# A change to a kernel

A Trainium2 kernel in Tile for eight cores. Each change is traced through the code before it is run; then its result is given, and at the end why.

## The inputs

From the reference program:

~~~python
D_MODEL = 1024
BATCH = 1
SEQ = 1024
DEPTH = 2
D_MIX = D_MODEL
GLA_HEADS = 4
GLA_WIDTH = D_MIX // 2
GLA_DV = GLA_WIDTH // GLA_HEADS
GLA_DK = GLA_DV // 2
GLA_LOWRANK = 16
GLA_TAU = 16.0
GLA_CHUNK = 64
DIL_HEADS = 4
DIL_WIDTH = D_MIX - GLA_WIDTH
DIL_HD = DIL_WIDTH // DIL_HEADS
DIL_PATTERNS = ((128, 1), (512, 4), (2048, 16))
ROPE_THETA = 10000.0
EPS = 1e-6
IN_SIZES = (GLA_HEADS * GLA_DK, GLA_HEADS * GLA_DK, GLA_WIDTH, GLA_WIDTH, GLA_LOWRANK,
            DIL_WIDTH, DIL_WIDTH, DIL_WIDTH, DIL_WIDTH)
IN_COLS = sum(IN_SIZES)
kernel_name = "hybrid_gla_dilated_parallel_heads"
_drawn_inputs = setup_float32
def setup_float32(seed: int = 0) -> dict:
    key = jax.random.key(0)
    ks = jax.random.split(key, 14)
    f = jnp.float32
    nrm = lambda k, shape, s: jax.random.normal(k, shape, f) * s
    return {
        "x": nrm(ks[0], (BATCH, SEQ, D_MODEL), 1.0),
        "c": nrm(ks[1], (BATCH, D_MODEL), 1.0),
        "w_ada": nrm(ks[2], (DEPTH, D_MODEL, 3 * D_MODEL), D_MODEL ** -0.5),
        "b_ada": nrm(ks[3], (DEPTH, 3 * D_MODEL), 0.02),
        "g_pre": 1.0 + nrm(ks[4], (DEPTH, D_MODEL), 0.02),
        "w_in": nrm(ks[5], (DEPTH, D_MODEL, IN_COLS), D_MODEL ** -0.5),
        "w_gate_up": nrm(ks[6], (DEPTH, GLA_LOWRANK, GLA_HEADS * GLA_DK), GLA_LOWRANK ** -0.5),
        "b_gate_up": nrm(ks[7], (DEPTH, GLA_HEADS * GLA_DK), 0.1),
        "g_gla": 1.0 + nrm(ks[8], (DEPTH, GLA_WIDTH), 0.02),
        "g_dil": 1.0 + nrm(ks[9], (DEPTH, DIL_WIDTH), 0.02),
        "w_out": nrm(ks[10], (DEPTH, D_MIX, D_MODEL), D_MIX ** -0.5),
        "g_post": 1.0 + nrm(ks[11], (DEPTH, D_MODEL), 0.02),
    }
def setup_float32(seed=0):
    import zlib
    import numpy as np
    out = dict(_drawn_inputs(seed))
    spreads = {}
    factors = {'g_gla': 4.886, 'g_dil': 5.12, 'g_post': 3.809}
    for name, (base, spread) in spreads.items():
        noise = np.random.default_rng([zlib.crc32(name.encode()), seed]).standard_normal(out[name].shape)
        drawn = base * np.exp(spread * noise) if base else spread * noise
        out[name] = __import__('jax').numpy.asarray(drawn.astype(out[name].dtype))
    for name, factor in factors.items():
        out[name] = (out[name] * factor).astype(out[name].dtype)
    return out
def setup_inputs():
    return {k: jnp.asarray(v).astype(jnp.bfloat16) for k, v in setup_float32(0).items()}
~~~

## The kernel

This version passes the check below.

~~~python
import contextlib
import numpy as np
import ml_dtypes
import concourse.bass as bass
from concourse import mybir
from concourse.libnrt import PhysicalAddress
from concourse.replica_groups import get_dma_mask_from_physical, get_hbm_peer, logical_to_physical_core_id
BF = mybir.dt.bfloat16
F32 = mybir.dt.float32
ACT = mybir.ActivationFunctionType
ALU = mybir.AluOpType
AX = mybir.AxisListType
GROUPS = [list(range(8))]
EPS = 1e-6
NEG = -1e30
def input_shard_spec():
    r8 = ("core_a", "core_b", "hbm")
    return {
        "x": (None, r8, None),
        "w_ada": (None, None, r8),
        "b_ada": (None, r8),
    }
def make_tables():
    n = np.arange(128)
    u, tm = n // 64, n % 64
    same = u[:, None] == u[None, :]
    le = tm[:, None] <= tm[None, :]
    tb = (same & le) / 16.0
    te = (same & ~le) / 16.0
    ind = np.stack([(u == 0), (u == 1)], 1) / 16.0
    amask = (same & le).astype(np.float32)
    ident = np.eye(128)
    rot = np.zeros((128, 128))
    for m in range(64):
        rot[m + 64, m] = -1.0
        rot[m, m + 64] = 1.0
    ones = np.ones((128, 128))
    mean = np.full((128, 128), 1.0 / 128.0)
    q = np.arange(128)[:, None]
    k = np.arange(128)[None, :]
    own_add, own_c = [], []
    for dl in (3, 2, 1, 0):
        d = 128 * dl + q - k
        c = ((d >= 0) & (d <= 64)).astype(int) + ((d >= 0) & (d <= 256) & (d % 2 == 0)) + ((d >= 0) & (d % 8 == 0))
        own_add.append(np.where(c > 0, 0.0, NEG))
        own_c.append(c.T.astype(np.float32))
    own_c += [np.ones((128, 128)), np.ones((128, 128))]
    oth = []
    for s in range(2):
        row = []
        for dl in (1, 0):
            dist = 2 * (128 * dl + q - k) + 2 * s - 1
            row.append(np.where((dist >= 0) & (dist <= 128), 0.0, NEG))
        oth.append(np.concatenate(own_add + row, 1))
    cst = np.concatenate([tb, -tb, te, ind, amask, ident, rot, ones, mean] + own_c, 1)
    f = 10000.0 ** (-np.arange(0, 128, 2, dtype=np.float64) / 128.0)
    cs = np.zeros((2, 128, 1024))
    for par in range(2):
        ang = np.concatenate([f, f])[:, None] * (2 * np.arange(512) + par)[None, :]
        cs[par, :, :512] = np.cos(ang)
        cs[par, :, 512:] = np.sin(ang)
    b = ml_dtypes.bfloat16
    return cst.astype(b), np.stack(oth, 0).astype(b), cs.astype(b)
O_TB, O_NB, O_TE, O_IND = 0, 128, 256, 384
O_AM = 386
O_ID = O_AM + 128
O_ROT = O_ID + 128
O_ONE = O_ROT + 128
O_MEAN = O_ONE + 128
O_C = O_MEAN + 128
O_END = O_C + 768
def kernel(tc, ins, outs):
    nc = tc.nc
    x_d, out_d = ins["x"], outs[0]
    cst_np, oth_np, cs_np = make_tables()
    idn_d = nc.inline_tensor(np.eye(128).astype(ml_dtypes.bfloat16), name="idn_tab")
    cst_d = nc.inline_tensor(cst_np, name="cst_tab")
    oth_d = nc.inline_tensor(oth_np, name="oth_tab")
    cs_d = nc.inline_tensor(cs_np, name="cs_tab")
    flag_d = nc.inline_tensor(np.stack([np.zeros((128, 1)), np.ones((128, 1))]).astype(np.float32), name="flag_tab")
    pid = nc.partition_id()
    s_ = pid % 2
    h_ = pid // 2
    half_ = pid // 4
    with contextlib.ExitStack() as es:
        es.enter_context(tc.manual_schedule(engines={mybir.EngineType.PE, mybir.EngineType.SP}))
        es.enter_context(nc.allow_low_precision("bf16 compute"))
        es.enter_context(nc.allow_non_contiguous_dma("small vectors"))
        P1 = es.enter_context(tc.sbuf_pool(name="p1", bufs=1))
        P2 = es.enter_context(tc.sbuf_pool(name="p2", bufs=1))
        P3 = es.enter_context(tc.sbuf_pool(name="p3", bufs=2))
        PB = es.enter_context(tc.psum_pool(name="pb", bufs=2))
        PS = es.enter_context(tc.psum_pool(name="ps", bufs=4))
        def ps(dt=F32):
            return PS.tile([128, 512 if dt == F32 else 1024], dt, name="bank")
        def ps2():
            return PB.tile([128, 1024], F32, name="wide")
        nc.scalar.preload_act_table_set("natural_log_exp_and_others")
        modT = [P1.tile([128, 8, 3], F32, name=f"modT{l}") for l in range(2)]
        hP = [[P1.tile([128, 2, 8, 128], BF, name=f"hP{l}_{i}") for i in range(4)] for l in range(2)]
        stR = [P1.tile([64, 8, 128], BF, name=f"stR{l}") for l in range(2)]
        rg = [P1.tile([128, 8, 128], BF, name=f"rg{l}") for l in range(2)]
        rd = [P1.tile([128, 8, 64], BF, name=f"rd{l}") for l in range(2)]
        kX = [P1.tile([128, 512], BF, name=f"kX{l}") for l in range(2)]
        vX = [P1.tile([128, 4, 128], BF, name=f"vX{l}") for l in range(2)]
        fin = [P1.tile([128, 7, 256], BF, name=f"fin{i}") for i in range(4)]
        for i in range(4):
            nc.gpsimd.memset(fin[i][:].rearrange("p r f -> p (r f)").bitcast(F32), 0.0)
        shared = [t[:] for t in (modT + hP[0] + hP[1] + stR + rg + rd + fin + kX + vX)]
        xb = P1.tile([128, 1024], BF, name="xb")
        vecC = P1.tile([8, 128], BF, name="vecC")
        vecA = P1.tile([22, 128], BF, name="vecA")
        vecB = P1.tile([20, 128], BF, name="vecB")
        idn = P1.tile([128, 128], BF, name="idn")
        wa = [P1.tile([128, 8, 384], BF, name=f"wa{l}", tag="wa") for l in range(2)]
        cst = P1.tile([128, O_END], BF, name="cst")
        csr = P1.tile([128, 1024], BF, name="csr")
        mk = P1.tile([128, 768], BF, name="mk")
        flag = P1.tile([128, 1], F32, name="flag")
        W = [{nm: P1.tile([128, 8, 320 if nm == "G" else 128], BF, name=f"W{nm}{l}") for nm in "GKQzZV"} for l in range(2)]
        wlr = [P1.tile([128, 8, 16], BF, name=f"wlr{l}") for l in range(2)]
        wup = [P1.tile([16, 64], BF, name=f"wup{l}") for l in range(2)]
        bgz = [P1.tile([128, 64], BF, name=f"bgz{l}") for l in range(2)]
        wo = [[P1.tile([128, 4, 1024], BF, name=f"wo{l}_{i}", tag=f"wo{i}") for i in range(2)] for l in range(2)]
        gate_t = [P1.tile([128, 4], BF, name=f"gate_t{l}") for l in range(5)]
        epst = P1.tile([128, 1], F32, name="epst")
        nc.vector.memset(epst[:], EPS)
        warm = P1.tile([128, 512], BF, name="warm")
        nc.vector.memset(warm[:], 0.0)
        zero8 = P1.tile([64, 8], F32, name="zero8")
        nc.vector.memset(zero8[:], 0.0)
        dd = P1.tile([64, 9], F32, name="dd")
        nc.vector.memset(dd[:, 0:1], 1.0)
        kend = P1.tile([128, 4, 2, 64], BF, name="kend")
        nc.gpsimd.memset(kend[:], 0.0)
        dz = P1.tile([64, 64, 8], F32, name="dz")
        nc.gpsimd.memset(dz[:], 0.0)
        for l in range(2):
            nc.vector.memset(bgz[l][:], 0.0)
        SEG = {"q": (0, 64), "k": (256, 64), "v": (512, 128), "z": (1024, 128),
               "K": (2064, 128), "Q": (1552, 128), "V": (2576, 128), "Z": (3088, 128)}
        GOFF = {"q": 0, "k": 64, "v": 192}
        def load_seg(eng, l, names):
            wv = ins["w_in"][l].rearrange("(k p) c -> p k c", p=128)
            for nm in names:
                off, n = SEG[nm]
                dst = W[l]["G"][:, :, GOFF[nm]:GOFF[nm] + n] if nm in GOFF else W[l][nm][:]
                eng.dma_start(out=dst, in_=wv[:, :, bass.ds(h_ * n + off, n)])
        def load_lr(eng, l):
            wv = ins["w_in"][l].rearrange("(k p) c -> p k c", p=128)
            eng.dma_start(out=wlr[l][:], in_=wv[:, :, 1536:1552])
            eng.dma_start(out=wup[l][:], in_=ins["w_gate_up"][l][:, bass.ds(h_ * 64, 64)])
            eng.dma_start(out=bgz[l][0:1, :], in_=ins["b_gate_up"][l:l + 1, bass.ds(h_ * 64, 64)])
        nc.sync.dma_start(out=xb[:], in_=x_d[0])
        nc.scalar.dma_start(out=idn[:], in_=idn_d[:, :])
        nc.scalar.dma_start(out=wa[0][:], in_=ins["w_ada"][0].rearrange("(k p) c -> p k c", p=128))
        nc.sync.dma_start(out=vecC[:], in_=ins["c"][0].rearrange("(k p) -> k p", p=128))
        nc.sync.dma_start(out=vecA[0:16, :], in_=ins["g_pre"].rearrange("l (k p) -> (l k) p", p=128))
        nc.sync.dma_start(out=vecA[16:22, :], in_=ins["b_ada"].rearrange("l (k p) -> (l k) p", p=128))
        load_lr(nc.sync, 0)
        load_seg(nc.sync, 0, "qkv")
        nc.sync.dma_start(out=vecB[0:16, :], in_=ins["g_post"].rearrange("l (k p) -> (l k) p", p=128))
        nc.sync.dma_start(out=vecB[16:18, :], in_=ins["g_gla"][:, bass.ds(h_ * 128, 128)])
        nc.sync.dma_start(out=vecB[18:20, :], in_=ins["g_dil"][:, bass.ds(h_ * 128, 128)])
        def after(dst, src):
            nc.vector.tensor_copy(dst, src)
        def late_loads(src):
            after(W[0]["K"][0:1, 0, 0:4], src)
            load_seg(nc.sync, 0, "K")
            nc.sync.dma_start(out=cst[:, 0:O_C], in_=cst_d[:, 0:O_C])
            load_seg(nc.sync, 0, "Q")
            nc.sync.dma_start(out=csr[:], in_=cs_d[bass.ds(s_, 1), :, :].rearrange("a p n -> p (a n)"))
            nc.sync.dma_start(out=flag[:], in_=flag_d[bass.ds(s_, 1), :, :].rearrange("a p n -> p (a n)"))
            load_seg(nc.sync, 0, "VzZ")
            nc.sync.dma_start(out=mk[:], in_=oth_d[bass.ds(s_, 1), :, :].rearrange("a p n -> p (a n)"))
            nc.sync.dma_start(out=cst[:, O_C:O_END], in_=cst_d[:, O_C:O_END])
            load_wo(0, 0)
        def gate(i, src):
            nc.sync.dma_start(out=gate_t[i][0:src.shape[0], :], in_=src)
        def load_wo(l, hf):
            e = slice(4 * hf, 4 * hf + 4)
            nc.sync.dma_start(out=wo[l][hf][:], in_=ins["w_out"][l].rearrange("(k p) c -> p k c", p=128)[:, e, :])
        ident = idn[:]
        om = P1.tile([128, 256], BF, name="om")
        nc.vector.memset(om[:, 0:128], 1.0)
        nc.vector.memset(om[:, 128:256], 1.0 / 128.0)
        onesm = om[:, 0:128]
        meanm = om[:, 128:256]
        cc = es.enter_context(tc.collective(replica_groups=GROUPS, shared_outs=shared, sems=24))
        sems = list(cc.sems)
        def bcast(dst, src, **kw):
            sem = sems.pop(0)
            inc = cc.remote_dma_broadcast_einops(dst, src, remote_sem=sem, **kw)
            cc.wait_inc(sem, inc, acquire=[dst])
        def to_partner(dst, src):
            sem = sems.pop(0)
            for arm in tc.SwitchCoreId([mybir.EngineType.Pool], n=128):
                peer = get_hbm_peer(arm.pa)
                cc.remote_dma(dst, src, remote_sem=sem, pid=peer.peer_pid, routing_id=peer.peer_routing_id,
                              dma_engine_mask=peer.peer_dma_mask)
            cc.wait_inc(sem, 16, acquire=[dst])
        def rstd_of(ss, n, name):
            t = P2.tile([128, 1], F32, name=name + "_a")
            nc.scalar.activation(t[:], ss, ACT.Ln, scale=1.0 / n, bias=epst[:])
            o = P2.tile([128, 1], F32, name=name + "_b")
            nc.scalar.activation(o[:], t[:], ACT.Exp, scale=-0.5)
            return o
        cT = P1.tile([128, 8], F32, name="cT")
        VT = P1.tile([128, 50], F32, name="VT")
        sc = P1.tile([128, 8], BF, name="c_s")
        def cond_vector():
            pv0 = ps(BF)
            nc.tensor.transpose(pv0[:, 0:8], vecC[:], idn[0:8, 0:8])
            nc.vector.tensor_copy(cT[:], pv0[:, 0:8])
            pv2 = ps(BF)
            nc.tensor.transpose(pv2[:, 0:22], vecA[:], idn[0:22, 0:22])
            e = P1.tile([128, 8], F32, name="c_e")
            nc.scalar.activation(e[:], cT[:], ACT.Exp, scale=-1.0)
            nc.scalar.activation(e[:], e[:], ACT.Ln, bias=1.0)
            r = P1.tile([128, 8], F32, name="c_r")
            nc.scalar.activation(r[:], e[:], ACT.Exp, scale=-1.0)
            nc.vector.tensor_tensor(sc[:], cT[:], r[:], ALU.mult)
            nc.vector.tensor_copy(VT[:, 8:30], pv2[:, 0:22])
        def vec_late():
            pv1 = ps(BF)
            nc.tensor.transpose(pv1[:, 0:20], vecB[:], idn[0:20, 0:20])
            nc.vector.tensor_copy(VT[:, 30:50], pv1[:, 0:20])
        mods = {}
        def mod_mine(l):
            pm = ps()
            for m in range(3):
                for k in range(8):
                    nc.tensor.matmul(pm[:, m:m + 1], wa[l][:, k, m * 128:(m + 1) * 128], sc[:, k:k + 1],
                                     start=(k == 0), stop=(k == 7))
            mm = P1.tile([128, 3], F32, name=f"mod_mine{l}")
            nc.vector.tensor_tensor(mm[:], pm[:, 0:3], VT[:, 24 + 3 * l:27 + 3 * l], ALU.add)
            bcast(modT[l][:], mm[:], repeat="R p f -> S p R f")
        def mod_use(l):
            mt = modT[l][:].rearrange("p a b -> p (a b)")
            gs = P1.tile([128, 8], F32, name=f"gs{l}")
            nc.vector.scalar_tensor_tensor(gs[:], mt[:, 8:16], 1.0, VT[:, 8 + 8 * l:16 + 8 * l], ALU.add, ALU.mult)
            ggc = P1.tile([128, 8], BF, name=f"ggc{l}")
            mods[l] = (mt, gs, ggc)
        def gate_bcast(l):
            ggc = mods[l][2]
            ggb = P1.tile([128, 1024], BF, name=f"ggb{l}", tag="ggb")
            for hf in range(2):
                pg = ps()
                for d in range(4):
                    e = hf * 4 + d
                    nc.tensor.matmul(pg[:, d * 128:(d + 1) * 128], ggc[:, e:e + 1].to_broadcast([128, 128]), ident,
                                     start=True, stop=True)
                nc.scalar.copy(ggb[:, hf * 512:(hf + 1) * 512], pg[:])
            return ggb
        def fold_a(l):
            plr = ps(BF)
            for k in range(8):
                nc.tensor.transpose(plr[0:16, k * 128:(k + 1) * 128], wlr[l][:, k, :], ident)
            lrT = P2.tile([16, 1024], BF, name="lrT")
            nc.vector.tensor_copy(lrT[:], plr[0:16, 0:1024])
            return lrT
        def fold_b(l, lrT):
            pwz = ps()
            for k in range(8):
                nc.tensor.matmul(pwz[:, k * 64:(k + 1) * 64], lrT[:, k * 128:(k + 1) * 128], wup[l][:], start=True, stop=True)
            nc.vector.tensor_copy(W[l]["G"][:, :, 128:192], pwz[:].rearrange("p (k c) -> p k c", k=8))
        def turn(parts):
            pt = [ps(), ps()]
            for k in (0, 4, 1, 5, 2, 6, 3, 7):
                c = slice(k * 128, (k + 1) * 128)
                for n, (xbf, dg) in enumerate(parts):
                    nc.tensor.matmul(pt[k // 4][:, (k % 4) * 128:(k % 4 + 1) * 128], xbf[:, c], dg[:],
                                     start=(n == 0), stop=(n == len(parts) - 1))
            return pt
        def send_h(l, pt):
            mt, gs, _ = mods[l]
            hm = P1.tile([128, 4, 2, 128], BF, name=f"hm{l}", tag="hm")
            for i in range(4):
                nc.scalar.activation(hm[:, i, 0, :], pt[0][:, i * 128:(i + 1) * 128], ACT.Identity,
                                     bias=mt[:, i:i + 1], scale=gs[:, i:i + 1])
                k = i + 4
                nc.vector.tensor_scalar(hm[:, i, 1, :], pt[1][:, i * 128:(i + 1) * 128], gs[:, k:k + 1], mt[:, k:k + 1],
                                        ALU.mult, ALU.add)
                bcast(hP[l][i][:], hm[:, i], repeat="R p k f -> S p k R f")
            return hm
        def keep_busy(n, lh=None):
            pw = ps()
            for _ in range(n):
                nc.tensor.matmul(pw[:], ident if lh is None else lh, warm[:], start=True, stop=True)
        def silu_gate(pz, g, name):
            e = P2.tile([128, 512], F32, name="sg_e", tag="sg_e")
            nc.scalar.activation(e[:], pz[:], ACT.Exp, scale=-1.0)
            nc.scalar.activation(e[:], e[:], ACT.Ln, bias=1.0)
            r = P2.tile([128, 512], BF, name="sg_r")
            nc.scalar.activation(r[:], e[:], ACT.Exp, scale=-1.0)
            zg = P2.tile([128, 512], BF, name=name, tag=name)
            nc.vector.scalar_tensor_tensor(zg[:], pz[:], g, r[:], ALU.mult, ALU.mult)
            return zg
        def layer(l, xt, sxx, last, mid, late, residual, at_state, at_rg, at_rd):
            w = W[l]
            wG = w["G"]
            order = [0, 4, 1, 5, 2, 6, 3, 7]
            def hk(k):
                return hP[l][k % 4][:, k // 4]
            def own(k):
                return hk(k).rearrange("p r (j q) -> p (r j) q", q=2)[:, :, bass.ds(s_, 1)].rearrange("p a q -> p (a q)")
            pg = ps2()
            pgv = pg[:].rearrange("p (t c) -> p t c", t=4)
            gvp = ps()
            pk = ps()
            pq = ps()
            def k_proj(i):
                nc.tensor.matmul(pk[:], w["K"][:, order[i], :], own(order[i]), start=(i == 0), stop=(i == 7))
            def q_proj(i):
                nc.tensor.matmul(pq[:], w["Q"][:, order[i], :], own(order[i]), start=(i == 0), stop=(i == 7))
            for i, k in enumerate(order):
                if l == 1 and i >= 2:
                    k_proj(i - 2)
                    q_proj(i - 2)
                for t in range(4):
                    lh = hk(k)[:, bass.ds(4 * s_ + t, 1), :].rearrange("p a f -> p (a f)")
                    nc.tensor.matmul(pgv[:, t, 0:192], lh, wG[:, k, 0:192], start=(i == 0 and t % 2 == 0), stop=False)
                    nc.tensor.matmul(gvp[:, t * 128:(t + 1) * 128], lh, wG[:, k, 192:320],
                                     start=(i == 0 and t == 0), stop=(i == 7 and t == 3))
            for t in range(4):
                nc.tensor.matmul(pgv[:, t, 128:192], onesm, bgz[l][:], start=False, stop=(t % 2 == 1))
            la_a = P2.tile([128, 4, 64], F32, name="la_a")
            nc.scalar.activation(la_a[:], pgv[:, :, 128:192], ACT.Abs)
            nc.scalar.activation(la_a[:], la_a[:], ACT.Exp, scale=-1.0)
            nc.scalar.activation(la_a[:], la_a[:], ACT.Ln, bias=1.0)
            la = P2.tile([128, 4, 64], BF, name="la")
            nc.vector.scalar_tensor_tensor(la[:], pgv[:, :, 128:192], 0.0, la_a[:], ALU.min, ALU.subtract)
            for i in range(6 if l == 1 else 0, 8):
                k_proj(i)
            kb = P2.tile([128, 512], BF, name="kb")
            nc.scalar.copy(kb[:], pk[:])
            for i in range(6 if l == 1 else 0, 8):
                q_proj(i)
            qb = P2.tile([128, 512], BF, name="qb")
            nc.vector.tensor_copy(qb[:], pq[:])
            def rotate_in(src):
                ra = P3.tile([128, 512], BF, name="ra")
                rc = P3.tile([128, 512], BF, name="rc")
                nc.vector.tensor_tensor(ra[:], src, csr[:, 0:512], ALU.mult)
                nc.vector.tensor_tensor(rc[:], src, csr[:, 512:1024], ALU.mult)
                return ra, rc
            rk0 = rotate_in(kb[:])
            rq = rotate_in(qb[:])
            gv = P2.tile([128, 4, 128], BF, name="gv")
            nc.vector.tensor_copy(gv[:].rearrange("p t c -> p (t c)"), gvp[:])
            nc.vector.tensor_tensor(mods[l][2][:], mods[l][0][:, 16:24], VT[:, 30 + 8 * l:38 + 8 * l], ALU.mult)
            pe = ps2()
            laf = la[:].rearrange("p t c -> p (t c)")
            def decay():
                nc.tensor.matmul(pe[:, 512:768], cst[:, O_TE:O_TE + 128], laf, start=True, stop=True)
                for i, o in enumerate((O_TB, O_NB)):
                    nc.tensor.matmul(pe[:, i * 256:(i + 1) * 256], cst[:, o:o + 128], laf, start=True, stop=True)
                for t in range(4):
                    nc.tensor.matmul(pe[0:64, 768 + 2 * t:770 + 2 * t], la[:, t, :], cst[:, O_IND:O_IND + 2], start=True, stop=True)
            pv_ = ps()
            def v_block(b):
                for i, k in enumerate(order):
                    lh = hk(k)[:, 2 * b:2 * b + 2, :].rearrange("p r (j q) -> p (r j) q", q=2)[:, :, bass.ds(s_, 1)]
                    nc.tensor.matmul(pv_[:, b * 128:(b + 1) * 128], lh.rearrange("p a q -> p (a q)"), w["V"][:, k, :],
                                     start=(i == 0), stop=(i == 7))
            def rotate(rin, name, scale=None):
                ra, rc = rin
                pr = ps()
                nc.tensor.matmul(pr[:], ident, ra[:], start=True, stop=False)
                nc.tensor.matmul(pr[:], cst[:, O_ROT:O_ROT + 128], rc[:], start=False, stop=True)
                o = P2.tile([128, 512], BF, name=name)
                if scale is not None:
                    nc.scalar.mul(o[:], pr[:], scale)
                else:
                    nc.scalar.copy(o[:], pr[:])
                return o
            v_block(0)
            v_block(1)
            decay()
            kO = rotate(rk0, "kO")
            to_partner(kX[l][:], kO[:])
            E = P2.tile([128, 3, 4, 64], F32, name="E")
            nc.scalar.activation(E[:].rearrange("p i t c -> p (i t c)"), pe[:, 0:768], ACT.Exp)
            nc.scalar.activation(dd[:, 1:9], pe[0:64, 768:776], ACT.Exp)
            nc.scalar.activation(dz[:, :, 1:8], pe[0:64, 769:776].unsqueeze(1).to_broadcast([64, 64, 7]), ACT.Exp)
            for u in range(2):
                r = slice(64 * u, 64 * u + 64)
                nc.vector.tensor_tensor(kend[r, :, u, :], pgv[r, :, 64:128], E[r, 2], ALU.mult)
            qke = P2.tile([128, 4, 2, 64], BF, name="qke")
            nc.vector.tensor_tensor(qke[:], pgv[:, :, 0:128].rearrange("p t (i c) -> p t i c", i=2),
                                    E[:, 0:2].rearrange("p i t c -> p t i c"), ALU.mult)
            v_block(2)
            v_block(3)
            qT = rotate(rq, "qT", 128.0 ** -0.5)
            vr = P2.tile([128, 4, 128], BF, name="vr")
            nc.scalar.copy(vr[:].rearrange("p b f -> p (b f)"), pv_[:])
            to_partner(vX[l][:], vr[:])
            pcs = ps2()
            for n in range(8):
                for b in range(2):
                    nc.tensor.matmul(pcs[0:64, b * 512:(b + 1) * 512].rearrange("p (v n) -> p v n", n=8)[:, :, n],
                                     kend[:, n // 2, n % 2, :], gv[:, n // 2, b * 64:(b + 1) * 64], start=True, stop=True)
            ptq = ps(BF)
            for t in range(4):
                nc.tensor.transpose(ptq[:, t * 128:(t + 1) * 128], qke[:, t].rearrange("p i c -> p (i c)"), ident)
            qeT = P2.tile([64, 512], BF, name="qeT")
            nc.scalar.mul(qeT[:], ptq[0:64, 0:512], 0.125)
            keT = P2.tile([64, 512], BF, name="keT")
            nc.scalar.copy(keT[:], ptq[64:128, 0:512])
            Sb = P2.tile([64, 1024], BF, name="Sb")
            for b in range(2):
                c = slice(b * 512, (b + 1) * 512)
                nc.vector.tensor_tensor_scan(Sb[:, c], dz[:].rearrange("p v n -> p (v n)"), pcs[0:64, c], 0.0, ALU.mult, ALU.add)
            Sv = Sb[:].rearrange("p (v n) -> p v n", n=8)
            st = P1.tile([64, 128], BF, name=f"st{l}")
            nc.vector.tensor_copy(st[:], Sv[:, :, 7])
            bcast(stR[l][:], st[:], repeat="R p f -> S p R f")
            at_state()
            D = P2.tile([64, 8], F32, name="D")
            nc.vector.tensor_tensor_scan(D[:], dd[:, 0:8], zero8[:], flag[0:64, :], ALU.mult, ALU.add)
            qdT = P2.tile([64, 8, 64], BF, name="qdT")
            nc.gpsimd.tensor_tensor(qdT[:], qeT[:].rearrange("p (n i) -> p n i", n=8),
                                    D[:].unsqueeze(2).to_broadcast([64, 8, 64]), ALU.mult)
            def intra():
                pA = ps()
                for t in range(4):
                    nc.tensor.matmul(pA[:, t * 128:(t + 1) * 128], keT[:, t * 128:(t + 1) * 128], qeT[:, t * 128:(t + 1) * 128], start=True, stop=True)
                return pA
            def scores(b):
                no, nx = 128 * (b + 1), (256 if b else 128)
                sc_ = ps2()
                q_b = qT[:, b * 128:(b + 1) * 128]
                nc.tensor.matmul(sc_[:, 512 - no:512], q_b, kO[:, 0:no], start=True, stop=True)
                nc.tensor.matmul(sc_[:, 768 - nx:768], q_b, kX[l][:, no - nx:no], start=True, stop=True)
                ms = P3.tile([128, 768], F32, name="ms")
                nm = P3.tile([128, 1], F32, name="nm")
                def cols(t):
                    if b:
                        return t[:, 512 - no:768]
                    return t[:, 256:768].rearrange("p (a c) -> p a c", a=2)[:, :, 128:256]
                nc.vector.tensor_tensor_reduce(cols(ms), cols(sc_), cols(mk), -1.0, 1e30, ALU.add, ALU.min, nm[:])
                pr = P3.tile([128, 768], BF, name="prob", bufs=4)
                po_ = pr[:, 0:no + nx]
                nc.scalar.activation(po_ if b else po_.rearrange("p (a c) -> p a c", a=2), cols(ms), ACT.Exp, scale=-1.0, bias=nm[:])
                return pr
            def weigh(b, pr):
                nch = b + 1 + (2 if b else 1)
                pt = ps(BF)
                for j in range(nch):
                    nc.tensor.transpose(pt[:, j * 128:(j + 1) * 128], pr[:, j * 128:(j + 1) * 128], ident)
                pT = P3.tile([128, 768], BF, name="pT", bufs=4)
                c0 = O_C + 128 * (3 - b)
                nc.vector.tensor_tensor(pT[:, 0:nch * 128], pt[:, 0:nch * 128], cst[:, c0:c0 + nch * 128], ALU.mult)
                return pT
            def pv(b, pT, pOD, c):
                nch = b + 1 + (2 if b else 1)
                for j in range(nch):
                    vt = vr[:, j, :] if j <= b else vX[l][:, b - (nch - 1 - j), :]
                    nc.tensor.matmul(pOD[:, c:c + 128], vt, pT[:, j * 128:(j + 1) * 128], start=(j == 0), stop=(j == nch - 1))
                for j in range(nch):
                    nc.tensor.matmul(pOD[:, 256 + c:384 + c], onesm, pT[:, j * 128:(j + 1) * 128], start=(j == 0), stop=(j == nch - 1))
            pzg = ps()
            for i, k in enumerate(order):
                nc.tensor.matmul(pzg[:], w["z"][:, k, :], hk(k)[:, bass.ds(4 * s_, 4), :], start=(i == 0), stop=(i == 7))
            pr3 = scores(3)
            pr2 = scores(2)
            pA = intra()
            AT = P2.tile([128, 4, 128], BF, name="AT")
            nc.vector.tensor_tensor(AT[:], pA[:].rearrange("p (t i) -> p t i", t=4),
                                    cst[:, O_AM:O_AM + 128].unsqueeze(1).to_broadcast([128, 4, 128]), ALU.mult)
            pzd = ps()
            for i, k in enumerate(order):
                nc.tensor.matmul(pzd[:], w["Z"][:, k, :], own(k), start=(i == 0), stop=(i == 7))
            pT3 = weigh(3, pr3)
            zgG = silu_gate(pzg, VT[:, 46 + l:47 + l], "zgG")
            pr1 = scores(1)
            zgD = silu_gate(pzd, VT[:, 48 + l:49 + l], "zgD")
            po = ps()
            for t in range(4):
                nc.tensor.matmul(po[:, t * 128:(t + 1) * 128], gv[:, t, :], AT[:, t, :], start=(t == 0), stop=False)
            for n in range(1, 8):
                nc.tensor.matmul(po[:, n * 64:(n + 1) * 64], Sv[:, :, n - 1], qeT[:, n * 64:(n + 1) * 64], start=False, stop=False)
            nc.tensor.matmul(po[:], stR[l][:, bass.ds(h_ * 2, 1), :].rearrange("p a f -> p (a f)"),
                             qdT[:].rearrange("p n i -> p (n i)"), start=False, stop=True)
            sq = P2.tile([128, 512], BF, name="sq")
            nc.scalar.activation(sq[:], po[:], ACT.Square)
            oz = P2.tile([128, 512], BF, name="oz")
            nc.vector.tensor_tensor(oz[:], po[:], zgG[:], ALU.mult)
            pT2 = weigh(2, pr2)
            pr0 = scores(0)
            pm = ps()
            nc.tensor.matmul(pm[:], meanm, sq[:], start=True, stop=True)
            rl = P2.tile([128, 512], F32, name="rl", tag="sg_e")
            nc.scalar.activation(rl[:], pm[:], ACT.Ln, bias=epst[:])
            rr = P2.tile([128, 512], BF, name="rr")
            nc.scalar.activation(rr[:], rl[:], ACT.Exp, scale=-0.5)
            yg = P1.tile([128, 2, 512], BF, name=f"yg{l}", tag="yg")
            nc.vector.tensor_tensor(yg[:, 0, :], oz[:], rr[:], ALU.mult)
            nc.vector.tensor_tensor(yg[:, 1, :], oz[:], rr[:], ALU.mult)
            bcast(rg[l][:], yg[:].rearrange("p a (t f) -> p (a t) f", t=4), rearrange="R p S f -> S p R f")
            at_rg()
            pOD1 = ps()
            pv(3, pT3, pOD1, 128)
            pT1 = weigh(1, pr1)
            pv(2, pT2, pOD1, 0)
            pT0 = weigh(0, pr0)
            yd = P1.tile([128, 8, 64], BF, name=f"yd{l}", tag="yd")
            ydf = yd[:].rearrange("p a b -> p (a b)")
            def finish_a(b0, pOD):
                c = slice(b0 * 128, b0 * 128 + 256)
                sqd = P3.tile([128, 2, 256], BF, name="sqd")
                nc.scalar.activation(sqd[:, 0, :], pOD[:, 0:256], ACT.Square)
                nc.scalar.activation(sqd[:, 1, :], pOD[:, 256:512], ACT.Square, scale=EPS ** 0.5)
                ozd = P3.tile([128, 256], BF, name="ozd")
                nc.vector.tensor_tensor(ozd[:], pOD[:, 0:256], zgD[:, c], ALU.mult)
                return sqd, ozd
            def finish_b(b0, fa):
                sqd, ozd = fa
                c = slice(b0 * 128, b0 * 128 + 256)
                pmd = ps()
                nc.tensor.matmul(pmd[:, 0:256], meanm, sqd[:, 0, :], start=True, stop=False)
                nc.tensor.matmul(pmd[:, 0:256], ident, sqd[:, 1, :], start=False, stop=True)
                ed = P3.tile([128, 256], F32, name="ed")
                nc.scalar.activation(ed[:], pmd[:, 0:256], ACT.Ln)
                rzd = P3.tile([128, 256], BF, name="rzd")
                nc.scalar.activation(rzd[:], ed[:], ACT.Exp, scale=-0.5)
                nc.vector.tensor_tensor(ydf[:, c], ozd[:], rzd[:], ALU.mult)
            fa2 = finish_a(2, pOD1)
            pOD0 = ps()
            pv(1, pT1, pOD0, 128)
            pv(0, pT0, pOD0, 0)
            fa0 = finish_a(0, pOD0)
            mid()
            finish_b(2, fa2)
            CG = ((0, 512), (512, 256), (768, 256))
            po2 = []
            def out_gla(e):
                lh = rg[l][:, bass.ds(2 * e + half_, 1), :].rearrange("p a f -> p (a f)")
                for g, (c0, n) in enumerate(CG):
                    nc.tensor.matmul(po2[g][:, 0:n], lh, wo[l][0][:, e, c0:c0 + n], start=(e == 0), stop=False)
            finish_b(0, fa0)
            residual()
            bcast(rd[l][:], yd[:], rearrange="R p S f -> S p R f")
            at_rd()
            ggb = gate_bcast(l)
            late()
            po2 += [ps() for _ in CG]
            for e in range(4):
                out_gla(e)
            yT = P1.tile([128, 4, 128], BF, name=f"yT{l}", tag="yT")
            for h in range(4):
                nc.vector.tensor_copy(yT[:, h, :].rearrange("p (j q) -> p q j", q=2), rd[l][:, 2 * h:2 * h + 2, :])
            for g, (c0, n) in enumerate(CG):
                for h in range(4):
                    nc.tensor.matmul(po2[g][:, 0:n], yT[:, h, :], wo[l][1][:, h, c0:c0 + n], start=False, stop=(h == 3))
            s2 = P2.tile([128, 3], F32, name="s2")
            su = P2.tile([128, 3], F32, name="su")
            sxu = P2.tile([128, 3], F32, name="sxu")
            uu = P2.tile([128, 1024], F32 if last else BF, name=f"uu{l}", tag="uuL" if last else "uu")
            def act_sq(src, n, acc):
                junk = P3.tile([128, 512], BF, name="junk")
                nc.scalar.activation(junk[:, 0:n], src, ACT.Square, accum_out=acc)
            def cross(g):
                c0, n = CG[g]
                junk = P3.tile([128, 512], BF, name="junk")
                nc.vector.scalar_tensor_tensor(junk[:, 0:n], uu[:, c0:c0 + n], 2.0, xt[:, c0:c0 + n], ALU.mult, ALU.mult,
                                               accum_out=sxu[:, g:g + 1])
            def scaled(g):
                c0, n = CG[g]
                nc.vector.tensor_tensor(uu[:, c0:c0 + n], po2[g][:, 0:n], ggb[:, c0:c0 + n], ALU.mult)
            act_sq(po2[0][:], 512, s2[:, 0:1])
            scaled(0)
            if not last:
                act_sq(uu[:, 0:512], 512, su[:, 0:1])
                cross(0)
            b0 = P2.tile([128, 2], F32, name="post_c")
            nc.vector.tensor_scalar(b0[:, 0:1], s2[:, 0:1], 1.0 / 1024.0, EPS, ALU.mult, ALU.add)
            act_sq(po2[1][:, 0:256], 256, s2[:, 1:2])
            scaled(1)
            act_sq(po2[2][:, 0:256], 256, s2[:, 2:3])
            scaled(2)
            nc.vector.scalar_tensor_tensor(b0[:, 1:2], s2[:, 1:2], 1.0 / 1024.0, b0[:, 0:1], ALU.mult, ALU.add)
            t = P2.tile([128, 1], F32, name="post_a")
            nc.scalar.activation(t[:], s2[:, 2:3], ACT.Ln, scale=1.0 / 1024.0, bias=b0[:, 1:2])
            rs = P1.tile([128, 1], F32, name=f"rs{l}")
            nc.scalar.activation(rs[:], t[:], ACT.Exp, scale=-0.5)
            if last:
                return uu, rs
            act_sq(uu[:, 512:1024], 512, su[:, 1:2])
            for g in (1, 2):
                cross(g)
            keep_busy(5)
            t1 = P2.tile([128, 3], F32, name="t1")
            nc.vector.tensor_scalar(t1[:, 0:1], su[:, 1:2], su[:, 0:1], rs[:], ALU.add, ALU.mult)
            nc.vector.tensor_scalar(t1[:, 1:2], sxu[:, 1:2], sxu[:, 0:1], sxu[:, 2:3], ALU.add, ALU.add)
            nc.vector.tensor_scalar(t1[:, 2:3], t1[:, 0:1], t1[:, 1:2], rs[:], ALU.add, ALU.mult)
            keep_busy(6, uu[:, 512:640])
            t2 = P2.tile([128, 1], F32, name="pre_a")
            nc.scalar.activation(t2[:], t1[:, 2:3], ACT.Ln, scale=1.0 / 1024.0, bias=sxx)
            rs2 = P2.tile([128, 1], F32, name="pre_b")
            nc.scalar.activation(rs2[:], t2[:], ACT.Exp, scale=-0.5)
            dgx = P2.tile([128, 128], BF, name="dg")
            nc.vector.tensor_scalar(dgx[:], ident, rs2[:], None, ALU.mult)
            dgu = P2.tile([128, 128], BF, name="dgu")
            nc.vector.tensor_scalar(dgu[:], ident, rs2[:], rs[:], ALU.mult, ALU.mult)
            mod_use(l + 1)
            send_h(l + 1, turn([(xb, dgx), (uu, dgu)]))
            keep_busy(6)
            return uu, rs
        ss0 = P1.tile([128, 2], F32, name="ss0")
        junk0 = P2.tile([128, 1024], BF, name="junk0", tag="xn")
        nc.scalar.activation(junk0[:, 0:512], xb[:, 0:512], ACT.Square, accum_out=ss0[:, 0:1])
        nc.vector.scalar_tensor_tensor(junk0[:, 512:1024], xb[:, 512:1024], 1.0, xb[:, 512:1024], ALU.mult, ALU.mult,
                                       accum_out=ss0[:, 1:2])
        ss1 = P1.tile([128, 1], F32, name="ss1")
        nc.vector.tensor_tensor(ss1[:], ss0[:, 0:1], ss0[:, 1:2], ALU.add)
        with tc.manual_schedule(engines={mybir.EngineType.DVE, mybir.EngineType.PE, mybir.EngineType.SP}):
            rs0 = rstd_of(ss1[:], 1024.0, "pre")
            sxx = P1.tile([128, 1], F32, name="sxx")
            nc.vector.tensor_scalar(sxx[:], ss1[:], 1.0 / 1024.0, EPS, ALU.mult, ALU.add)
            dg0 = P2.tile([128, 128], BF, name="dg")
            nc.vector.tensor_scalar(dg0[:], ident, rs0[:], None, ALU.mult)
            cond_vector()
            pt0 = turn([(xb, dg0)])
            mod_mine(0)
            mod_use(0)
            hm = send_h(0, pt0)
            late_loads(hm[0:1, 3, 1, 0:4])
            lr0 = fold_a(0)
            fold_b(0, lr0)
            vec_late()
        keep_busy(3)
        def loads_1():
            gate(0, stR[0][:, 7, 0:4])
            load_wo(0, 1)
            nc.sync.dma_start(out=wa[1][:], in_=ins["w_ada"][1].rearrange("(k p) c -> p k c", p=128))
            load_lr(nc.sync, 1)
            load_seg(nc.sync, 1, "qkK")
        def loads_2():
            gate(1, rg[0][:, 7, 0:4])
            load_seg(nc.sync, 1, "v")
        def loads_3():
            gate(2, rd[0][:, 7, 0:4])
            load_seg(nc.sync, 1, "QVzZ")
        def loads_4():
            gate(3, hP[1][3][:, 1, 7, 0:4])
            load_wo(1, 0)
        def loads_5():
            gate(4, stR[1][:, 7, 0:4])
            load_wo(1, 1)
        def mid0():
            mod_mine(1)
        def late0():
            fold_b(1, fold_a(1))
        uu0, rs_0 = layer(0, xb, sxx[:], False, mid0, late0, lambda: None, loads_1, loads_2, loads_3)
        loads_4()
        x1 = P1.tile([128, 1024], F32, name="x1")
        def residual():
            nc.gpsimd.tensor_tensor(x1[:], uu0[:], rs_0[:].to_broadcast([128, 1024]), ALU.mult)
            nc.gpsimd.tensor_tensor(x1[:], x1[:], xb[:], ALU.add)
        uu1, rs_1 = layer(1, x1, None, True, lambda: None, lambda: None, residual, loads_5, lambda: None, lambda: None)
        xn = P2.tile([128, 1024], BF, name="xn", tag="xn")
        for hf in range(4):
            cs = slice(hf * 256, (hf + 1) * 256)
            nc.vector.scalar_tensor_tensor(xn[:, cs], uu1[:, cs], rs_1[:], x1[:, cs], ALU.mult, ALU.add)
        fsem = [sems.pop(0) for _ in range(4)]
        for arm in tc.SwitchCoreId([mybir.EngineType.Pool], n=128):
            base = arm.logical - arm.logical % 8
            root = PhysicalAddress.from_phys(logical_to_physical_core_id(base, 0), node_id=0)
            if arm.logical == base:
                for hf in range(4):
                    total = 0
                    for r in range(1, 8):
                        src = logical_to_physical_core_id(base + r, 0)
                        total += bin(get_dma_mask_from_physical(src, root.phys)).count("1")
                    cc.wait_inc(fsem[hf], total, acquire=[fin[hf][:]])
            else:
                for hf in range(4):
                    cc.remote_dma(fin[hf][:, arm.logical - base - 1, :], xn[:, hf * 256:(hf + 1) * 256],
                                  remote_sem=fsem[hf], pid=root.pnc, routing_id=root.rid,
                                  dma_engine_mask=get_dma_mask_from_physical(arm.pa.phys, root.phys))
        nc.sync.dma_start(out=out_d[0, 0:128, :], in_=xn[:])
        ov = out_d[0, 128:1024, :].rearrange("(r p) d -> p r d", p=128)
        for hf in range(4):
            eng = nc.sync if hf % 2 == 0 else nc.scalar
            eng.dma_start(out=ov[:, :, hf * 256:(hf + 1) * 256], in_=fin[hf][:])
~~~

## The check

Each version is built for the chip and then run in the instruction-level simulator with its race detector on. The run must end, and the outputs must be finite and agree with the reference within bounds. A version can fail by a data race, a semaphore race, a deadlock, NaN or inf, wrong values, a read of memory that it has not written, or a refusal by the build. The simulator fills memory that was never written with NaN and refuses most reads of bytes that still belong to an earlier tile. Tile gives a tile its slot at its first write; tiles of one tag take their slots in the order in which the code first writes them, while other ready work may be reordered; a deadlock over slots is found when the kernel is built.

## Change 1, to the kernel above

~~~diff
--- before.py
+++ after.py
@@ -264,29 +264,31 @@
             for k in range(8):
                 nc.tensor.matmul(pwz[:, k * 64:(k + 1) * 64], lrT[:, k * 128:(k + 1) * 128], wup[l][:], start=True, stop=True)
             nc.vector.tensor_copy(W[l]["G"][:, :, 128:192], pwz[:].rearrange("p (k c) -> p k c", k=8))
-        def turn(parts):
-            pt = [ps(), ps()]
+        def turn(parts, own_banks):
+            wa_, wd = ps2(), ps2()
+            at = {k: (wa_ if k < 4 else wd)[:, (k % 2) * 512 + (k % 4 // 2) * 128:(k % 2) * 512 + (k % 4 // 2 + 1) * 128]
+                  for k in range(8)}
+            if own_banks:
+                for k in (0, 4, 1, 5):
+                    at[k] = ps()[:, 0:128]
             for k in (0, 4, 1, 5, 2, 6, 3, 7):
                 c = slice(k * 128, (k + 1) * 128)
                 for n, (xbf, dg) in enumerate(parts):
-                    nc.tensor.matmul(pt[k // 4][:, (k % 4) * 128:(k % 4 + 1) * 128], xbf[:, c], dg[:],
-                                     start=(n == 0), stop=(n == len(parts) - 1))
-            return pt
-        def send_h(l, pt):
+                    nc.tensor.matmul(at[k], xbf[:, c], dg[:], start=(n == 0), stop=(n == len(parts) - 1))
+            return at
+        def send_h(l, at):
             mt, gs, _ = mods[l]
             hm = P1.tile([128, 4, 2, 128], BF, name=f"hm{l}", tag="hm")
             for i in range(4):
-                nc.scalar.activation(hm[:, i, 0, :], pt[0][:, i * 128:(i + 1) * 128], ACT.Identity,
-                                     bias=mt[:, i:i + 1], scale=gs[:, i:i + 1])
+                nc.scalar.activation(hm[:, i, 0, :], at[i], ACT.Identity, bias=mt[:, i:i + 1], scale=gs[:, i:i + 1])
                 k = i + 4
-                nc.vector.tensor_scalar(hm[:, i, 1, :], pt[1][:, i * 128:(i + 1) * 128], gs[:, k:k + 1], mt[:, k:k + 1],
-                                        ALU.mult, ALU.add)
+                nc.vector.tensor_scalar(hm[:, i, 1, :], at[k], gs[:, k:k + 1], mt[:, k:k + 1], ALU.mult, ALU.add)
                 bcast(hP[l][i][:], hm[:, i], repeat="R p k f -> S p k R f")
             return hm
         def keep_busy(n, lh=None):
-            pw = ps()
+            pw = ps2()
             for _ in range(n):
-                nc.tensor.matmul(pw[:], ident if lh is None else lh, warm[:], start=True, stop=True)
+                nc.tensor.matmul(pw[:, 0:512], ident if lh is None else lh, warm[:], start=True, stop=True)
         def silu_gate(pz, g, name):
             e = P2.tile([128, 512], F32, name="sg_e", tag="sg_e")
             nc.scalar.activation(e[:], pz[:], ACT.Exp, scale=-1.0)
@@ -532,18 +534,20 @@
             fa0 = finish_a(0, pOD0)
             mid()
             finish_b(2, fa2)
-            CG = ((0, 512), (512, 256), (768, 256))
+            CG = ((0, 256), (256, 256), (512, 256), (768, 256))
             po2 = []
             def out_gla(e):
                 lh = rg[l][:, bass.ds(2 * e + half_, 1), :].rearrange("p a f -> p (a f)")
                 for g, (c0, n) in enumerate(CG):
                     nc.tensor.matmul(po2[g][:, 0:n], lh, wo[l][0][:, e, c0:c0 + n], start=(e == 0), stop=False)
             finish_b(0, fa0)
-            residual()
+            residual(gv[0:1, 0, 0:4])
             bcast(rd[l][:], yd[:], rearrange="R p S f -> S p R f")
             at_rd()
             ggb = gate_bcast(l)
             late()
+            if not last:
+                mod_use(l + 1)
             po2 += [ps() for _ in CG]
             for e in range(4):
                 out_gla(e)
@@ -553,58 +557,65 @@
             for g, (c0, n) in enumerate(CG):
                 for h in range(4):
                     nc.tensor.matmul(po2[g][:, 0:n], yT[:, h, :], wo[l][1][:, h, c0:c0 + n], start=False, stop=(h == 3))
-            s2 = P2.tile([128, 3], F32, name="s2")
-            su = P2.tile([128, 3], F32, name="su")
-            sxu = P2.tile([128, 3], F32, name="sxu")
-            uu = P2.tile([128, 1024], F32 if last else BF, name=f"uu{l}", tag="uuL" if last else "uu")
-            def act_sq(src, n, acc):
-                junk = P3.tile([128, 512], BF, name="junk")
-                nc.scalar.activation(junk[:, 0:n], src, ACT.Square, accum_out=acc)
+            s2 = P2.tile([128, 4], F32, name="s2")
+            su = P2.tile([128, 4], F32, name="su")
+            sxu = P2.tile([128, 4], F32, name="sxu")
+            sm = P2.tile([128, 8], F32, name="sm")
+            uu = P2.tile([128, 1024], F32 if last else BF, name=f"uu{l}")
+            def act_sq(src, acc):
+                junk = P3.tile([128, 256], BF, name="junka")
+                nc.scalar.activation(junk[:], src, ACT.Square, scale=1.0 / 32.0, accum_out=acc)
             def cross(g):
                 c0, n = CG[g]
-                junk = P3.tile([128, 512], BF, name="junk")
-                nc.vector.scalar_tensor_tensor(junk[:, 0:n], uu[:, c0:c0 + n], 2.0, xt[:, c0:c0 + n], ALU.mult, ALU.mult,
+                junk = P3.tile([128, 256], BF, name="junkd")
+                nc.vector.scalar_tensor_tensor(junk[:], uu[:, c0:c0 + n], 2.0 / 1024.0, xt[:, c0:c0 + n], ALU.mult, ALU.mult,
                                                accum_out=sxu[:, g:g + 1])
             def scaled(g):
                 c0, n = CG[g]
+                act_sq(po2[g][:, 0:n], s2[:, g:g + 1])
                 nc.vector.tensor_tensor(uu[:, c0:c0 + n], po2[g][:, 0:n], ggb[:, c0:c0 + n], ALU.mult)
-            act_sq(po2[0][:], 512, s2[:, 0:1])
-            scaled(0)
-            if not last:
-                act_sq(uu[:, 0:512], 512, su[:, 0:1])
-                cross(0)
-            b0 = P2.tile([128, 2], F32, name="post_c")
-            nc.vector.tensor_scalar(b0[:, 0:1], s2[:, 0:1], 1.0 / 1024.0, EPS, ALU.mult, ALU.add)
-            act_sq(po2[1][:, 0:256], 256, s2[:, 1:2])
-            scaled(1)
-            act_sq(po2[2][:, 0:256], 256, s2[:, 2:3])
-            scaled(2)
-            nc.vector.scalar_tensor_tensor(b0[:, 1:2], s2[:, 1:2], 1.0 / 1024.0, b0[:, 0:1], ALU.mult, ALU.add)
-            t = P2.tile([128, 1], F32, name="post_a")
-            nc.scalar.activation(t[:], s2[:, 2:3], ACT.Ln, scale=1.0 / 1024.0, bias=b0[:, 1:2])
-            rs = P1.tile([128, 1], F32, name=f"rs{l}")
-            nc.scalar.activation(rs[:], t[:], ACT.Exp, scale=-0.5)
+            def add3(o, v):
+                nc.vector.tensor_scalar(o, v[:, 0:1], v[:, 1:2], v[:, 2:3], ALU.add, ALU.add)
+            for g in range(4):
+                scaled(g)
+                if g == 2:
+                    add3(sm[:, 0:1], s2)
+                    nc.vector.tensor_scalar(sm[:, 1:2], sm[:, 0:1], EPS, None, ALU.add)
+                if g and not last:
+                    if g == 3:
+                        t = P2.tile([128, 1], F32, name="post_a")
+                        nc.scalar.activation(t[:], s2[:, 3:4], ACT.Ln, bias=sm[:, 1:2])
+                        rs = P1.tile([128, 1], F32, name=f"rs{l}")
+                        nc.scalar.activation(rs[:], t[:], ACT.Exp, scale=-0.5)
+                    c0, n = CG[g - 1]
+                    act_sq(uu[:, c0:c0 + n], su[:, g - 1:g])
+                    cross(g - 1)
             if last:
+                t = P2.tile([128, 1], F32, name="post_a")
+                nc.scalar.activation(t[:], s2[:, 3:4], ACT.Ln, bias=sm[:, 1:2])
+                rs = P1.tile([128, 1], F32, name=f"rs{l}")
+                nc.scalar.activation(rs[:], t[:], ACT.Exp, scale=-0.5)
                 return uu, rs
-            act_sq(uu[:, 512:1024], 512, su[:, 1:2])
-            for g in (1, 2):
-                cross(g)
-            keep_busy(5)
-            t1 = P2.tile([128, 3], F32, name="t1")
-            nc.vector.tensor_scalar(t1[:, 0:1], su[:, 1:2], su[:, 0:1], rs[:], ALU.add, ALU.mult)
-            nc.vector.tensor_scalar(t1[:, 1:2], sxu[:, 1:2], sxu[:, 0:1], sxu[:, 2:3], ALU.add, ALU.add)
-            nc.vector.tensor_scalar(t1[:, 2:3], t1[:, 0:1], t1[:, 1:2], rs[:], ALU.add, ALU.mult)
-            keep_busy(6, uu[:, 512:640])
+            act_sq(uu[:, 768:1024], su[:, 3:4])
+            cross(3)
+            keep_busy(3)
+            add3(sm[:, 2:3], su)
+            add3(sm[:, 3:4], sxu)
+            idr = P2.tile([128, 128], BF, name="idr")
+            nc.vector.tensor_scalar(idr[:], ident, rs[:], None, ALU.mult)
+            nc.vector.tensor_scalar(sm[:, 5:6], sxu[:, 3:4], sm[:, 3:4], None, ALU.add)
+            nc.vector.tensor_scalar(sm[:, 4:5], su[:, 3:4], sm[:, 2:3], rs[:], ALU.add, ALU.mult)
+            nc.vector.tensor_tensor(sm[:, 6:7], sm[:, 4:5], sm[:, 5:6], ALU.add)
+            keep_busy(4, uu[:, 768:896])
             t2 = P2.tile([128, 1], F32, name="pre_a")
-            nc.scalar.activation(t2[:], t1[:, 2:3], ACT.Ln, scale=1.0 / 1024.0, bias=sxx)
+            nc.scalar.activation(t2[:], sm[:, 6:7], ACT.Ln, scale=rs[:], bias=sxx)
             rs2 = P2.tile([128, 1], F32, name="pre_b")
             nc.scalar.activation(rs2[:], t2[:], ACT.Exp, scale=-0.5)
             dgx = P2.tile([128, 128], BF, name="dg")
             nc.vector.tensor_scalar(dgx[:], ident, rs2[:], None, ALU.mult)
             dgu = P2.tile([128, 128], BF, name="dgu")
-            nc.vector.tensor_scalar(dgu[:], ident, rs2[:], rs[:], ALU.mult, ALU.mult)
-            mod_use(l + 1)
-            send_h(l + 1, turn([(xb, dgx), (uu, dgu)]))
+            nc.scalar.activation(dgu[:], idr[:], ACT.Copy, scale=rs2[:])
+            send_h(l + 1, turn([(xb, dgx), (uu, dgu)], True))
             keep_busy(6)
             return uu, rs
         ss0 = P1.tile([128, 2], F32, name="ss0")
@@ -621,7 +632,7 @@
             dg0 = P2.tile([128, 128], BF, name="dg")
             nc.vector.tensor_scalar(dg0[:], ident, rs0[:], None, ALU.mult)
             cond_vector()
-            pt0 = turn([(xb, dg0)])
+            pt0 = turn([(xb, dg0)], False)
             mod_mine(0)
             mod_use(0)
             hm = send_h(0, pt0)
@@ -652,10 +663,11 @@
             mod_mine(1)
         def late0():
             fold_b(1, fold_a(1))
-        uu0, rs_0 = layer(0, xb, sxx[:], False, mid0, late0, lambda: None, loads_1, loads_2, loads_3)
+        uu0, rs_0 = layer(0, xb, sxx[:], False, mid0, late0, lambda src: None, loads_1, loads_2, loads_3)
         loads_4()
         x1 = P1.tile([128, 1024], F32, name="x1")
-        def residual():
+        def residual(src):
+            after(x1[0:1, 0:4], src)
             nc.gpsimd.tensor_tensor(x1[:], uu0[:], rs_0[:].to_broadcast([128, 1024]), ALU.mult)
             nc.gpsimd.tensor_tensor(x1[:], x1[:], xb[:], ALU.add)
         uu1, rs_1 = layer(1, x1, None, True, lambda: None, lambda: None, residual, loads_5, lambda: None, lambda: None)
~~~

### Trace

1. Hunks, in order.
   - `turn`: two "wide" tiles replace two "bank" tiles. With `own_banks`, pieces 0, 4, 1, 5 get their own "bank" tiles.
   - `send_h`: operands come from the dict `at`.
   - `keep_busy`: scratch moves from "bank" to "wide".
   - `CG`: four groups of 256 columns, so `po2` takes four "bank" tiles.
   - `residual(gv[...])`: gains an argument. `mod_use(l + 1)` moves ahead of `po2`.
   - Tail: statistics `s2`, `su`, `sxu` become [128,4]; `sm` [128,8] and `idr` are added; `post_c` and `t1` go; `junk` splits into `junka` and `junkd`; `uu` loses its explicit tags.
   - Callers: `turn(..., False)`, `lambda src: None`, and `after(x1[0:1, 0:4], src)`.

2. PSUM size. A "wide" tile is 1024 fp32 = 4 KiB = two banks, so two slots take 4 banks. "bank" has four slots of one bank. The total is 8, unchanged, and equals the eight 2 KiB banks that the Trainium skill's PSUM page gives.

3. `turn` indices: column = (k%2)*512 + (k%4//2)*128.
   - k=0 gives 0:128, k=1 gives 512:640, k=2 gives 128:256, k=3 gives 640:768, all in `wa_`.
   - k=4..7 repeat these in `wd`. No overlap, and none crosses a bank edge at 512.
   - With False there is one part per piece, so each matmul has start and stop. k=2 clears the bits of the bank holding k=0, but not its data, and nothing accumulates on k=0 later.
   - With True there are two parts. k=2 and k=3 are in different banks of `wa_`, k=6 and k=7 in different banks of `wd`, and 0, 4, 1, 5 are alone. No open group shares a bank.

4. Could ACT and DVE collide on one bank? `send_h` reads `at[0..3]` on ACT and `at[4..7]` on DVE. These lie in `wa_` and `wd`, or in separate "bank" tiles, which are different banks. A PE write of k=2 beside an ACT read of k=0 in `wa_` (False) is a same-tile pair, and Tile serializes it.

5. Slot order for "wide". In the prologue, `wa_` is first written at k=0 and `wd` at k=4, in order. `keep_busy(3)` then needs the slot of `wa_` or of `wd`, released by the ACT or DVE reads in `send_h(0)`. Those need `modT[0]`, whose matmuls in `mod_mine(0)` stand earlier on PE, as do fold and `vec_late`. No cycle.
   At the end of layer 0 the earlier wide tiles are `sc_` of scores 3, 2, 1, 0, read long before. Then come `keep_busy(3)`, `keep_busy(4)`, `wa_` (first write at k=2), `wd` (k=6), `keep_busy(6)`, then `pg` of layer 1, once the reads of pieces 2 and 3 or those of 6 and 7 have freed a slot. These reads need `gs`, `mt` and the PE pieces already issued.

6. Slot order for "bank". `po2 += [ps() for _ in CG]` now needs all four slots at `out_gla(0)`. The preceding users are `pg` twice (read by `nc.scalar.copy`), `plr` and `pwz` (read by DVE copies). None waits for `po2`. In `turn(True)` the four `ps()` calls run 0, 4, 1, 5, and the first writes have the same order. Their slots come free after `scaled(0..3)`. With `keep_busy` moved to "wide", no "bank" request stands between, so nothing holds a slot across this point. Layer 1 `gvp` waits only for `send_h` reads.

7. `mod_use(1)` moved: who writes `modT[1]`? `mid()` runs `mod_mine(1)` with its `bcast` and `cc.wait_inc(... acquire=[dst])`, ahead of `late()` and so ahead of the new place. DVE may block there until every core has sent. Could a peer's send depend on this core passing it? A send needs `wa[1]`, gated by `stR[0]`, whose `st` copy and broadcast come before; nothing after `mod_use` is needed. `gs1` is written before `send_h` uses it, and `VT[:, 16:24]` comes from `cond_vector`. Closed.

8. `residual(gv[0:1, 0, 0:4])`. In layer 1 `gv` was written by the `tensor_copy` from `gvp`; the new read is a further accessor before release, and no later `gv` tile exists. `after` writes bf16 to fp32 `x1[0:1, 0:4]`, then Pool writes all of `x1`; Tile orders that overlap. The four junk values are overwritten because the first Pool op covers [128,1024] and reads only `uu0` and `rs_0`. Layer 0's lambda accepts the argument.

9. Tail values. `act_sq` with scale 1/32 gives sum/1024.
   - g=0: `s2[0]` only. g=1: `s2[1]`, then `su[0]`, `sxu[0]`. g=2: `s2[2]`, `add3(sm[:,0:1], s2)` over columns 0–2, `sm[1]` adds EPS, then `su[1]`, `sxu[1]`.
   - g=3: `s2[3]`, `Ln(s2[3] + sm[1])`, `rs`, then `su[2]`, `sxu[2]`. After the loop `su[3]`, `sxu[3]`. Every column is written before its read.
   - With U = Σuu²/1024 and X = 2Σuu·x/1024, `sm[4]` = U·rs, `sm[5]` = X, `sm[6]` is their sum. `Ln(rs*sm[6] + sxx)` = Ln(rs²U + rs·X + sxx), as before, since `sxx` already holds the mean and EPS.
   - For `last`, `sm[1]` is set at g=2 and `rs` after the loop.

10. Operand legality. `scale=rs[:]`, `scale=rs2[:]` and `bias=sm[:, 1:2]` are fp32 [128,1] pointers in SBUF; the Trainium skill's ScalarE page allows pointer scale and bias. Copy appears in every table set, so no table switch. `tensor_scalar` pointer pairs are both fp32. `idr` adds one bf16 rounding, about 0.2–0.4 %, to `dgu`: small. `keep_busy(4, uu[:, 768:896])` reads what `scaled(3)` wrote.

11. Does SBUF still fit? Bytes per partition, with small tiles rounded to 32 (before the change):
    - P1: shared tiles 61632; `xb` to `flag` 16448; `W`, `wlr`, `wup`, `bgz` 31744; `wo` 16384; from `gate_t` to `om` 4896; vectors, `mod_mine`, `gs`, `ggc` 544; `ggb`, `hm`, `st`, `yg`, `yd`, `yT` 8704; `rs`, `ss0`, `ss1`, `sxx` 160; `x1` 4096. Sum 144608.
    - P2: 37152 (of this `E` 3072, both `uu` 6144, `xn` 2048, `sg_e` 2048, `lrT` 2048).
    - P3: 4096 + 6144 + 64 + 6144 + 6144 + 2048 + 1024 + 2048 + 1024 + 2048 = 30784.
    - Total 212544 against about 208 KiB.
    
    The change: `idr` +256, `sm` +32, `post_c` −32, `t1` −32; `junka` + `junkd` = 4×512 = the old 2×1024; statistics stay within 32. The new total is 212768, leaving 224. `uu0` and `uu1` as separate tags equal the old "uu" and "uuL"; if they shared a tag, less space would be used, and `uu0`'s last reader precedes the first write of `uu1`. It fits, narrowly; any reservation by the builder for constants is not printed, and no new constant tile is visible.

12. Weighing. No semaphore was added or removed, `sems` pops are unchanged, and slot orders close. The riskiest new access is the four-bank `po2` followed by four `ps()` in `turn`; it is closed by the reads in `scaled(g)` and by `pw = ps2()`. The remaining doubt is the few spare bytes. The forecast is a pass, with a build refusal for space as the main alternative.

Verdict before the run: it passes the check (chance of passing: 82 in 100).

### Result

The version passed the check.

## Why change 1 passed

A near version deadlocked:

~~~text
concourse.bass_interp.DeadlockException: Deadlock detected!
Tile bank_265 (needed by I-266, InstMatmult from kernel.py::233) is waiting for a slot of tag 'bank' (without tag= or offset=, a tile's tag is its name) of pool 'ps' (bufs=4); all of that tag's slots are held by bank_251, bank_252, bank_253, bank_254.
If the tiles on a line above must be live at the same time, raise bufs= for their tag or give some of them another tag.
Core 0, ins I-267, InstMatmult from kernel.py::233 deadlocked waiting for instruction I-266, InstMatmult from kernel.py::233 to start in instruction I-267
[cut]
~~~

From that version to this one:

~~~diff
--- before.py
+++ after.py
@@ -265,8 +265,11 @@
                 nc.tensor.matmul(pwz[:, k * 64:(k + 1) * 64], lrT[:, k * 128:(k + 1) * 128], wup[l][:], start=True, stop=True)
             nc.vector.tensor_copy(W[l]["G"][:, :, 128:192], pwz[:].rearrange("p (k c) -> p k c", k=8))
-        def turn(parts):
-            t0, t4, t1, t5, wa_, wd = ps(), ps(), ps(), ps(), ps2(), ps2()
-            at = {0: t0[:, 0:128], 4: t4[:, 0:128], 1: t1[:, 0:128], 5: t5[:, 0:128], 2: wa_[:, 0:128], 3: wa_[:, 512:640],
-                  6: wd[:, 0:128], 7: wd[:, 512:640]}
+        def turn(parts, own_banks):
+            wa_, wd = ps2(), ps2()
+            at = {k: (wa_ if k < 4 else wd)[:, (k % 2) * 512 + (k % 4 // 2) * 128:(k % 2) * 512 + (k % 4 // 2 + 1) * 128]
+                  for k in range(8)}
+            if own_banks:
+                for k in (0, 4, 1, 5):
+                    at[k] = ps()[:, 0:128]
             for k in (0, 4, 1, 5, 2, 6, 3, 7):
                 c = slice(k * 128, (k + 1) * 128)
@@ -613,5 +616,5 @@
             dgu = P2.tile([128, 128], BF, name="dgu")
             nc.scalar.activation(dgu[:], idr[:], ACT.Copy, scale=rs2[:])
-            send_h(l + 1, turn([(xb, dgx), (uu, dgu)]))
+            send_h(l + 1, turn([(xb, dgx), (uu, dgu)], True))
             keep_busy(6)
             return uu, rs
@@ -630,5 +633,5 @@
             nc.vector.tensor_scalar(dg0[:], ident, rs0[:], None, ALU.mult)
             cond_vector()
-            pt0 = turn([(xb, dg0)])
+            pt0 = turn([(xb, dg0)], False)
             mod_mine(0)
             mod_use(0)
~~~

The place most likely to break is the prologue's demand for "bank" slots ahead of `mod_mine(0)`. The pieces made by `turn` are read only in `send_h(0)`, and those reads need `gs` and `mt`, which come from `modT[0]`. `modT[0]` comes from `pm = ps()` in `mod_mine(0)`, which is a "bank" tile too.

In the near version `turn` took `t0, t4, t1, t5` from `ps()`, filling all four "bank" slots. `pm` then had to wait for reads that themselves wait for `pm`. The message fits: `bank_265`, needed by a matmul, waits while `bank_251` to `bank_254` hold every slot. Its matmul is on line 233: counted back from the hunk that puts the `pwz` matmul on line 265, that is `nc.tensor.matmul(pm[:, m:m + 1], ...` in `mod_mine`, so `bank_265` is `pm`. The four holders are the four tiles that `turn` took just before; the only earlier "bank" tiles, `pv0` and `pv2`, are freed by copies that need nothing from `pm`. The next matmul, I-267, waits for I-266 in PE order.

Here `pt0 = turn([(xb, dg0)], False)` puts all eight pieces into `wa_` and `wd`, so `turn` takes no "bank" slot and `pm` gets one. `True` remains only at the end of layer 0, where `mod_mine(1)` and `mod_use(1)` precede it. Those reads therefore need no further "bank" tile.

The deciding rule, that a tile waits for a free slot of its tag, comes from the message; the cycle comes from the code.

On a chip. No chip run of this version is shown, and a pass in the simulator leaves that open.

The trace in hindsight. Steps 5 and 6 decided the forecast, but step 5 followed only "wide" through the prologue, and step 6 took up "bank" only from the end of layer 0. Neither states that `pm` in `mod_mine(0)` needs a "bank" slot before `send_h(0)` can release the pieces of `turn`, nor that `False` leaves one free; the real risk was thus only half closed. Recounted, step 11 holds in its sums: 144608 + 37152 + 30784 = 212544, and +224 gives 212768 against about 208 KiB. Its doubt about an unprinted builder reservation was a guess, and the pass settles it for the build. Only the last sentence of step 4 rests on Tile's serializing of same-bank pairs of two engines; the rest of it rests on separate banks.

To carry over. When a helper's tiles move to another PSUM tag, count at each call site the slots they hold until read, and check whether those reads depend on a later tile of the same tag.
